# A change to a kernel

A Trainium2 kernel in raw Bass. Each change is traced through the code before it is run; then its result is given, and at the end why.

## The inputs

From the reference program:

~~~python
D_MODEL = 1024
BATCH = 1
SEQ = 256
DEPTH = 1
NORM_EPS = 1e-5
ATT_HEAD_DIM = 128
ATT_HEADS_PER_GROUP = 4
DILATED_GROUPS = ((128, 1), (512, 4), (2048, 16))
N_ATT_GROUPS = len(DILATED_GROUPS)
N_ATT_HEADS = N_ATT_GROUPS * ATT_HEADS_PER_GROUP
ATT_OUT_WIDTH = ATT_HEADS_PER_GROUP * ATT_HEAD_DIM
REL_BUCKETS = 32
REL_MAX_DIST = 2048
RET_HEADS = 4
RET_DK = 128
RET_DV = 256
RET_CHUNK = 128
ROPE_BASE = 10000.0
PROJ_SPLITS = (
    N_ATT_HEADS * ATT_HEAD_DIM, N_ATT_HEADS * ATT_HEAD_DIM, N_ATT_HEADS * ATT_HEAD_DIM,
    RET_HEADS * RET_DK, RET_HEADS * RET_DK,
    RET_HEADS * RET_DV, RET_HEADS * RET_DV,
    D_MODEL, D_MODEL,
)
PROJ_WIDTH = sum(PROJ_SPLITS)
PROJ_OFFSETS = tuple(int(v) for v in np.cumsum(PROJ_SPLITS)[:-1])
N_EXPERTS = 32
TOP_K = 4
D_EXPERT = 1024
SWIGLU_LIMIT = 7.0
SWIGLU_ALPHA = 1.702
MOE_BLOCK = 256
kernel_name = "hybrid_dilated_retention_moe_block"
_drawn_inputs = setup_inputs
def setup_inputs(seed: int = 0) -> dict:
    key = jax.random.key(seed)
    ks = jax.random.split(key, 16)
    D = D_MODEL
    nrm = jax.random.normal
    ret_w = RET_HEADS * RET_DV
    return {
        "x": nrm(ks[0], (BATCH, SEQ, D), jnp.float32),
        "norm_mix_g": 1.0 + 0.02 * nrm(ks[1], (DEPTH, D), jnp.float32),
        "w_in": nrm(ks[2], (DEPTH, D, PROJ_WIDTH), jnp.float32) * D ** -0.5,
        "rel_bias": 0.5 * nrm(ks[3], (REL_BUCKETS, N_ATT_HEADS), jnp.float32),
        "w_att_branch": nrm(ks[4], (DEPTH, ATT_OUT_WIDTH, D), jnp.float32) * ATT_OUT_WIDTH ** -0.5,
        "w_ret_branch": nrm(ks[5], (DEPTH, ret_w, D), jnp.float32) * ret_w ** -0.5,
        "w_out": nrm(ks[6], (DEPTH, D, D), jnp.float32) * D ** -0.5,
        "norm_ffn_g": 1.0 + 0.02 * nrm(ks[7], (DEPTH, D), jnp.float32),
        "w_router": nrm(ks[8], (DEPTH, D, N_EXPERTS), jnp.float32) * D ** -0.5,
        "b_router": 0.01 * nrm(ks[9], (DEPTH, N_EXPERTS), jnp.float32),
        "w1": nrm(ks[10], (DEPTH, N_EXPERTS, D, 2 * D_EXPERT), jnp.float32) * D ** -0.5,
        "b1": 0.01 * nrm(ks[11], (DEPTH, N_EXPERTS, 2 * D_EXPERT), jnp.float32),
        "w2": nrm(ks[12], (DEPTH, N_EXPERTS, D_EXPERT, D), jnp.float32) * D_EXPERT ** -0.5,
        "b2": 0.01 * nrm(ks[13], (DEPTH, N_EXPERTS, D), jnp.float32),
        "norm_final_g": 1.0 + 0.02 * nrm(ks[14], (D,), jnp.float32),
    }
def setup_inputs(seed=0):
    import zlib
    import numpy as np
    out = dict(_drawn_inputs(seed))
    spreads = {}
    factors = {'b1': 8.0, 'b2': 8.0, 'norm_final_g': 2.874}
    for name, (base, spread) in spreads.items():
        noise = np.random.default_rng([zlib.crc32(name.encode()), seed]).standard_normal(out[name].shape)
        drawn = base * np.exp(spread * noise) if base else spread * noise
        out[name] = jnp.asarray(drawn.astype(out[name].dtype))
    for name, factor in factors.items():
        out[name] = (out[name] * factor).astype(out[name].dtype)
    return out
~~~

## The kernel

This version passes the check below. Parts that the changes do not touch are left out, as marked.

~~~python
from contextlib import ExitStack
import numpy as np
import concourse.bass as bass
from concourse import mybir
ALU = mybir.AluOpType
ACT = mybir.ActivationFunctionType
AX = mybir.AxisListType
F32 = mybir.dt.float32
F32R = mybir.dt.float32r
BF16 = mybir.dt.bfloat16
I32 = mybir.dt.int32
U32 = mybir.dt.uint32
# ... lines 13 to 15 left out
KC = D // P
# ... lines 17 to 28 left out
N_EXP = 32
TOP_K = 4
F = 1024
CAP = 64
# ... lines 33 to 36 left out
W1_UNITS = 4
W1_ROWS = KC // W1_UNITS
W2_UNITS = 2
W2_ROWS = FQ // W2_UNITS
E_UNITS = W1_UNITS + W2_UNITS
PAIR_ROWS = 2 * W1_ROWS
UNIT_WORDS = W1_ROWS * 2 * F
RING = 10
TURN = 5
N_UNITS = N_EXP * E_UNITS
# ... lines 47 to 71 left out
    before = (p[:, None] < p[None, :]).astype(f)
# ... lines 73 to 91 left out
def hybrid_block_kernel(nc, x_in, g_mix, w_in, rel_bias, w_att, w_ret, w_out, g_ffn, w_router, b_router,
                        w1, b1, w2, b2, g_final, c_early, c_lasting, c_decay, c_onehot, c_mask, c_item,
                        c_expert, out):
    with ExitStack() as ctx:
        def sb(name, shape, dt=F32):
            return ctx.enter_context(nc.sbuf_tensor(name, shape, dt))
        def sem(name):
            return ctx.enter_context(nc.semaphore(name))
# ... lines 100 to 249 left out
        s_w0 = sem("first_weight_row_then_first_token_columns_high")
        s_rr = sem("ret_roots_done")
        s_rv = sem("ret_variances_ready")
        s_rsp = sem("residual_scale_parts_steps")
        s_h = sem("scaled_tokens_ready")
        s_ht = sem("normed_transposed")
        s_hte = sem("normed_transposed_high")
        s_htl = sem("normed_transposed_low")
        s_tabp = sem("bias_table_multiplied")
        s_tabd = sem("bias_table_ready")
        s_proje = sem("projection_stored")
        s_qkl = sem("query_key_low_sums_stored")
        s_qk = sem("queries_keys_stored")
        s_rotm = sem("swapped_pairs_landed")
        s_rotd = sem("rotary_done")
        s_sc = sem("scores_done")
        s_sce = sem("scores_stored")
        s_max = sem("maxima_ready")
        s_exp = sem("exps_done")
        s_norm = sem("probs_normed")
        s_pt = sem("probs_transposed")
        s_pte = sem("probs_transposed_stored")
        s_pv = sem("att_done")
        s_pvh = sem("att_high_stored")
        s_rs = sem("ret_scores_done")
        s_rse = sem("ret_scores_stored")
        s_ro = sem("ret_out_done")
        s_rg = sem("ret_gated")
        s_rt = sem("ret_transposed")
        s_rte = sem("ret_transposed_high")
        s_rtl = sem("ret_transposed_low")
        s_pvl = sem("att_low_stored")
        s_atg = sem("att_gated")
        s_mt = sem("merged_transposed")
        s_mg = sem("merged_ready")
        s_mh = sem("merged_high_parts")
        s_ml = sem("merged_low_parts")
        s_wo = sem("w_out_done")
        s_x2 = sem("residual_ready")
        s_r2 = sem("residual_scales_ready")
        s_slots0 = sem("first_tile_first_slots_ready")
        s_res = sem("residual_in_psum")
        s_xt = sem("x_transposed")
        s_xte = sem("first_tile_x_transposed_stored")
        s_lg = sem("logits_done")
        s_tk = sem("top_values_ready")
        s_tke = sem("gate_exps_done")
        s_mask = sem("routing_masks_ready")
        s_pos = sem("positions_done")
        s_table = sem("routing_tables_ready")
        s_bload = sem("biases_loaded")
        s_bias = sem("bias_parts_rounded")
        s_rest_b = sem("bias_rests_ready")
        s_fin = sem("final_ready")
        s_scattered = sem("scattered")
        s_wr = sem("router_scaled")
        s_hi = sem("residual_high_parts")
        s_rest = sem("residual_rests_ready")
        s_mid = sem("residual_middle_parts")
        s_xte1 = sem("second_tile_x_transposed_stored")
        s_lo = sem("residual_low_parts")
        s_bf = sem("bf16_tables_ready")
        class Steps:
            def __init__(self, name):
                self.w1_used = sem(f"{name}_w1_used")
                self.w2_used = sem(f"{name}_w2_used")
                self.sel1 = sem(f"{name}_first_bias_row_chosen")
                self.sel2 = sem(f"{name}_second_bias_row_chosen")
                self.slots = sem(f"{name}_slots_ready")
                self.wslots = sem(f"{name}_gated_slots_ready")
                self.gathered = sem(f"{name}_scales_then_tokens_gathered")
                self.scales = sem(f"{name}_scales_ready")
                self.x = sem(f"{name}_x_stored")
                self.g = sem(f"{name}_gate_clamped")
                self.sig = sem(f"{name}_sigmoid_done")
                self.act = sem(f"{name}_act_ready")
                self.at = sem(f"{name}_act_transposed")
                self.ate = sem(f"{name}_act_transposed_stored")
                self.ye = sem(f"{name}_y_stored")
                self.sw = sem(f"{name}_scatter_transposed")
# ... lines 330 to 337 stand in the diff
        s_used = sem("ring_units_used")
        s_xfirst = sem("first_rows_of_first_tokens_stored")
        s_extra1 = [sem(f"extra_w1_loaded{u}") for u in range(W1_UNITS)]
        s_extra2 = [sem(f"extra_w2_loaded{u}") for u in range(W2_UNITS)]
        def w1_part(n):
            return w1_flat[:, n * UNIT_WORDS:(n + 1) * UNIT_WORDS]
        def w2_part(n):
            return w2_flat[:, n * UNIT_WORDS:(n + 1) * UNIT_WORDS]
        ring = [w1_part(0), w1_part(1), w2_part(0), w2_part(1), two_behind_qk[:, 0:UNIT_WORDS],
                two_behind_qk[:, UNIT_WORDS:2 * UNIT_WORDS], A_QK[:, 0:UNIT_WORDS], behind_xb[:, :], w1_part(2), w1_part(3)]
        ring_pair = {0: w1_flat[:, 0:2 * UNIT_WORDS], 2: w2_flat[:, 0:2 * UNIT_WORDS], 4: two_behind_qk[:, :],
                     8: w1_flat[:, 2 * UNIT_WORDS:4 * UNIT_WORDS]}
        FIRST_PAIR = 26
        def hidden_columns(row, c):
            return row.rearrange("p (g q c j) -> p g c q j", g=2, c=2, j=W2_ROWS)[:, c // 2, c % 2]
        def w1_tile(flat):
            return flat.rearrange("p (j n) -> p j n", j=W1_ROWS)
        def w2_tile(flat):
            return flat.rearrange("p (j n) -> p j n", j=W2_ROWS)
        def w1_source(e, u):
            return w1_both(e, u)[:, u % 2 * W1_ROWS:(u % 2 + 1) * W1_ROWS, :]
        def w1_both(e, u):
            rows = PAIR_ROWS * P
            return w1[bass.ds(e, 1), u // 2 * rows:(u // 2 + 1) * rows, :].rearrange("e (p j) n -> p (e j) n", j=PAIR_ROWS)
        def w2_source(e, u):
            return w2_both(e)[:, u * W2_ROWS:(u + 1) * W2_ROWS, :]
        def w2_both(e):
            return w2[bass.ds(e, 1), :, :].rearrange("e (p j) n -> p (e j) n", j=FQ)
        HALF_UNITS = 3
        OUT_DONE = LAST_BRANCH + KC - 1
        def w1_number(e, u):
# ... lines 369 to 382 stand in the diff
        def load_w2(sp, e, u, n):
            flat, landed, _, _ = place(n)
            sp.dma_start(w2_tile(flat), w2_source(e, u)).then_inc(landed, 16)
# ... lines 386 to 392 stand in the diff
                        sp.dma_start(to[odd::2], source[odd::2]).then_inc(s_pair[n % RING // 2], 16)
                    continue
                for one in range(2):
                    if n + one >= RING + HALF_UNITS:
                        sp.wait_ge(s_used, used + n + one - RING + 1)
                        load_w1(sp, e, u + one, n + one)
        def load_expert_w2(sp, e, i, used):
            n = w2_number(i, 0)
            if n >= FIRST_PAIR and n % RING in ring_pair:
                to, source = ring_pair[n % RING].rearrange("p (j n) -> p j n", j=FQ), w2_both(e)
                sp.wait_ge(s_used, used + n + 1 - RING + 1)
                for odd in range(2):
                    sp.dma_start(to[odd::2], source[odd::2]).then_inc(s_pair[n % RING // 2], 16)
                return
            for u in range(W2_UNITS):
                sp.wait_ge(s_used, used + n + u - RING + 1)
                load_w2(sp, e, u, n + u)
        def rows_of(view):
            return view.rearrange("p (b q) -> p b q", q=P)
        def turned(view):
            return rows_of(view)[:, :, ::-1]
        def query_key_rows(g):
            return A_QK[:, g * 1024:(g + 1) * 1024].rearrange("p (c a q) -> p c a q", c=4, q=P)
        def by_row_pair(view):
            return view.rearrange("q (u p a b) -> q u a p b", p=P, a=2, b=W1_ROWS)
        def in_row_pairs(view):
            return view.rearrange("q (u a p b) -> q u a p b", p=P, a=2, b=W1_ROWS)
        def row_columns(view, k):
            return view.rearrange("q (u p b) -> q u b p", p=P, b=W1_ROWS)[:, k // W1_ROWS, k % W1_ROWS, :]
        def x_part(part, t):
            return x_parts[:, (0, 1, 2, 4, 5, 3)[2 * part + t], :]
        HALVES = [(t, h, slice(h * HALF, (h + 1) * HALF)) for t in range(TT) for h in range(2)]
        def unit_views(u):
            raw = win[u // UNITS % W_BUFS][:, 2 * (u % UNITS):2 * (u % UNITS) + 2, :]
            return raw, w_parts[:, u % UNITS, 0], w_parts[:, u % UNITS, 1]
        def branch_views(r):
            h, n = divmod(r, UNITS + 2)
            cols = slice(h * HALF, (h + 1) * HALF)
            raw = watt[:, 2 * n:2 * n + 2, cols] if n < 2 else wret[:, 2 * n - 4:2 * n - 2, cols]
            return raw, w_parts[:, r % UNITS, 0], w_parts[:, r % UNITS, 1]
        def wout_views(k):
            parts = w_parts[:, k if k < UNITS else k % 2, :, :, :].rearrange("p m a n -> p m (a n)")
            return wout[:, k, :], parts[:, 0], parts[:, 1]
        block = ctx.enter_context(nc.Block())
        @block.sync
        def _(sp):
            for t in range(TT):
                sp.dma_start(xb[:, t, :], x_in[t * P:(t + 1) * P, :]).then_inc(s_x[t], 16)
            for u in range(UNITS):
                rows = slice(2 * u * P, 2 * (u + 1) * P)
                sp.dma_start(win[0][:, 2 * u:2 * u + 2, :],
                             w_in[rows, GROUP_COLS[0]:GROUP_COLS[0] + HALF].rearrange("(k p) n -> p k n", p=P))\
                    .then_inc(s_quarter[u], 16)
            def load_win(g):
                if g >= W_BUFS:
                    sp.wait_ge(s_wl, UNITS * (g - W_BUFS + 1))
                for half in range(2):
                    src = w_in[half * HALF:(half + 1) * HALF, GROUP_COLS[g]:GROUP_COLS[g] + HALF]
                    sp.dma_start(win[g % W_BUFS][:, 4 * half:4 * half + 4, :],
                                 src.rearrange("(k p) n -> p k n", p=P)).then_inc(s_win[g % W_BUFS][half], 16)
            for g in range(1, 17):
                load_win(g)
                if g == 1:
                    sp.dma_start(lasting[:, P:5 * P], c_lasting[:, P:5 * P]).then_inc(s_last, 16)
                    sp.dma_start(rel_sb, rel_bias).then_inc(s_biasin, 16)
                    sp.dma_start(onehot_sb, c_onehot).then_inc(s_biasin, 16)
                    sp.dma_start(mask_sb, c_mask).then_inc(s_biasin, 16)
                    sp.dma_start(early, c_early).then_inc(s_early, 16)
                if g in (9, 10):
                    sp.wait_ge(s_bias, 12)
                    sp.wait_ge(s_tab, 16)
                    sp.wait_ge(s_qk, g - 2)
                    raw = A_QK[:, (g - 3) * 1024:(g - 2) * 1024]
                    for odd in range(2):
                        sp.dma_start(swapped[g - 9][odd::2, :], raw[1 - odd::2, :]).then_inc(s_rotm, 16)
                if g == 2:
                    for part in range(3):
                        rows = slice(part * N_EXP, (part + 1) * N_EXP)
                        sp.dma_start(bias_f[rows, 0:2 * F], b1).then_inc(s_bload, 16)
                        sp.dma_start(bias_f[rows, 2 * F:2 * F + D], b2).then_inc(s_bload, 16)
            sp.wait_ge(s_rs, RH)
            sp.dma_start(watt, w_att.rearrange("(k p) n -> p k n", p=P)).then_inc(s_watt, 16)
            load_win(17)
            sp.wait_ge(s_ro, TT)
            for half in range(2):
                sp.dma_start(wret[:, 4 * half:4 * half + 4, :],
                             w_ret[half * HALF:(half + 1) * HALF, :].rearrange("(k p) n -> p k n", p=P))\
                    .then_inc(s_wret, 16)
            load_win(18)
            sp.dma_start(wout[:, 0:5, :], w_out[0:5 * P, :].rearrange("(k p) n -> p k n", p=P)).then_inc(s_wouta, 16)
            sp.wait_ge(s_wl, UNITS * 18)
            load_w1(sp, 0, 1, 1)
            sp.wait_ge(s_wl, LAST_UNIT)
            load_w1(sp, 0, 0, 0)
            sp.wait_ge(s_wu, LAST_UNIT)
            for t in range(TT):
                sp.dma_start(xb[:, t, :], x_in[t * P:(t + 1) * P, :]).then_inc(s_x[t], 16)
            sp.dma_start(wout[:, 5:8, :], w_out[5 * P:D, :].rearrange("(k p) n -> p k n", p=P)).then_inc(s_woutb, 16)
            sp.wait_ge(s_wl, LAST_BRANCH)
            load_w1(sp, 0, 2, 2)
            load_w1(sp, 0, 3, 3)
            sp.wait_ge(s_wu, LAST_BRANCH)
            load_w1(sp, 1, 0, 4)
            load_w1(sp, 1, 1, 5)
            sp.wait_ge(s_mg, 2)
            load_w1(sp, 1, 2, 6)
            sp.wait_ge(s_wu, LAST_BRANCH + UNITS)
            load_w2(sp, 0, 1, 9)
            sp.wait_ge(s_wo, 3)
            load_w2(sp, 0, 0, 8)
            sp.wait_ge(s_x2, 2 * TT)
            load_w1(sp, 1, 3, 7)
            for u in range(HALF_UNITS):
                sp.wait_ge(s_wu, OUT_DONE + u + 1)
                sp.dma_start(w1_tile(ring[u])[:, 0, :], w1_source(2, u)[:, 0, :]).then_inc(s_pair[u // 2], 16)
                sp.wait_ge(s_used, u + 1)
                sp.dma_start(w1_tile(ring[u])[:, 1, :], w1_source(2, u)[:, 1, :]).then_inc(s_pair[u // 2], 16)
            for i in range(1, TURN):
                load_expert_w1(sp, i + 1, i + 1, 0)
                load_expert_w2(sp, i, i, 0)
            with sp.Fori(1, (N_EXP - 2) // TURN) as r:
                for i in range(TURN):
                    load_expert_w1(sp, r * TURN + i + 1, TURN + i + 1, (r - 1) * (TURN * E_UNITS))
                    load_expert_w2(sp, r * TURN + i, TURN + i, (r - 1) * (TURN * E_UNITS))
# ... lines 517 to 529 stand in the diff
                sp.dma_start(w2_tile(flat)[:, j, :], w2_source(N_EXP - 1, 1)[:, j, :]).then_inc(s_quarter[j], 16)
            sp.wait_ge(s_used, N_UNITS)
            sp.wait_ge(s_table, 1)
            n = sp.value_load(list_i[0:1, 0:1], min_val=0, max_val=MAX_EXTRA)
            with sp.If(n > 0):
                with sp.Fori(0, n) as i:
                    sp.wait_ge(s_scattered, i + N_EXP + 1)
                    e = sp.value_load(list_i[0:1, bass.ds(i + 32, 1)], min_val=0, max_val=N_EXP - 1)
                    for u in range(W1_UNITS):
                        sp.dma_start(w1_tile(w1_part(u)), w1_source(e, u)).then_inc(s_extra1[u], 16)
                    for u in range(W2_UNITS):
                        sp.dma_start(w2_tile(w2_part(u)), w2_source(e, u)).then_inc(s_extra2[u], 16)
            for n, (t, h, cols) in enumerate(HALVES):
                sp.wait_ge(s_fin, n + 1)
                sp.dma_start(out[t * P:(t + 1) * P, cols], xb[:, t, cols]).then_inc(s_out, 16)
            sp.wait_ge(s_out, 16 * 2 * TT)
        @block.gpsimd
        def _(pool):
            pool.memset(ones_bf[:, :], 1.0).then_inc(s_const, 1)
            pool.memset(warm, 1.0).then_inc(s_const, 1)
            pool.memset(eps_col, EPS).then_inc(s_const, 1)
            pool.wait_ge(s_last, 16)
            pool.tensor_copy(before_bf[:, :], lasting[:, P:2 * P]).then_inc(s_bf, 1)
            pool.wait_ge(s_bload, 96)
            for c in range(3):
                cols = slice(c * D, (c + 1) * D)
                if c:
                    pool.wait_ge(s_bias, 4 * c)
                pool.tensor_copy(bias[:, cols], bias_f[:, cols]).then_inc(s_bias, 1)
                for part in (1, 2):
                    rows = slice(part * N_EXP, (part + 1) * N_EXP)
                    pool.wait_ge(s_bias, 4 * c + part)
                    pool.tensor_tensor(bias_f[rows, cols], bias_f[rows, cols], bias[rows, cols], ALU.subtract)\
                        .then_inc(s_rest_b, 1)
                    pool.wait_ge(s_rest_b, 3 * c + part)
                    pool.tensor_copy(bias[rows, cols], bias_f[rows, cols]).then_inc(s_bias, 1)
                rows = slice(2 * N_EXP, 3 * N_EXP)
                pool.wait_ge(s_bias, 4 * c + 3)
                pool.tensor_tensor(bias_f[rows, cols], bias_f[rows, cols], bias[rows, cols], ALU.subtract)\
                    .then_inc(s_rest_b, 1)
                pool.wait_ge(s_rest_b, 3 * c + 3)
                pool.tensor_copy(bias[rows, cols], bias_f[rows, cols]).then_inc(s_bias, 1)
            pool.wait_ge(s_bias, 12)
            def rest_part(n):
                t, h, cols = HALVES[n]
                pool.wait_ge(s_hi, n + 1)
                pool.tensor_tensor(rest[:, t, cols], x2[:, t, cols], x_part(0, t)[:, cols], ALU.subtract).then_inc(s_rest, 1)
            def low_part(m):
                t, h, cols = HALVES[(2, 3, 0, 1)[m]]
                pool.wait_ge(s_mid, m + 1)
                pool.tensor_tensor(x_part(2, t)[:, cols], rest[:, t, cols], x_part(1, t)[:, cols], ALU.subtract)\
                    .then_inc(s_lo, 1)
            for n in range(4):
                rest_part(n)
            low_part(0)
            pool.wait_ge(s_r2, TT)
            pool.tensor_copy(rs_parts[:, 0, :], rstd).then_inc(s_rsp, 1)
            pool.wait_ge(s_rsp, 1)
            pool.tensor_tensor(rs_rest, rstd, rs_parts[:, 0, :], ALU.subtract).then_inc(s_rsp, 1)
            pool.wait_ge(s_rsp, 2)
            pool.tensor_copy(rs_parts[:, 1, :], rs_rest).then_inc(s_rsp, 1)
            pool.wait_ge(s_rsp, 3)
            pool.tensor_tensor(rs_parts[:, 2, :], rs_rest, rs_parts[:, 1, :], ALU.subtract).then_inc(s_rsp, 1)
            low_part(1)
            pool.wait_ge(main.x, 1)
            low_part(2)
            low_part(3)
            pool.wait_ge(s_lo, 2 * TT)
            pool.memset(sc_w, 0.0).then_inc(main.swe, 1)
            pool.memset(y_sb, 0.0).then_inc(main.ye, 1)
        @block.scalar
        def _(act):
            def store_projection(g):
                b = 2 * (g % 2)
                act.wait_ge(s_wu, UNITS * (g + 1))
                if g == 0:
                    act.activation(turned(A_QK[:, 0:1024]), rows_of(bank(b, 2)), ACT.Copy).then_inc(s_qk, 1)
                elif g < 8:
                    low_sums = ps[:, 2 * b:2 * b + 4, T:2 * T].rearrange("p c (a q) -> p c a q", q=P)
                    if g < GROUPS:
# ... lines 610 to 790 left out
            def store_act(s, i):
                act.wait_ge(s.at, i + 1)
# ... lines 793 to 803 left out
            act.wait_ge(main.at, N_EXP)
# ... lines 805 to 821 left out
        def _(pe):
# ... lines 823 to 829 left out
            def keep_busy(count):
                for _ in range(count):
# ... lines 832 to 881 left out
            def project_first():
                def products(u, w, tokens, opens, closes, rows=range(2)):
                    for kk in rows:
# ... lines 885 to 1034 left out
            def logits(t, ks):
                for k in ks:
                    rows = wr_sb[:, k, :].rearrange("p (a e) -> p a e", a=1).broadcast_to([P, 4, N_EXP])
                    mm = pe.matmul(ps[:, t, 0:P].rearrange("p (a e) -> p a e", a=4), xT[t][:, k, :], rows,
                                   start=(k == 0), stop=(k == KC - 1))
                return mm
            def fill(b, count):
                for _ in range(count):
# ... lines 1043 to 1106 left out
            def gather_first():
                pe.wait_ge(main.slots, 1)
                for part, (ready, count) in enumerate(((s_hi, 2 * TT), (s_mid, 2), (s_lo, 2))):
                    pe.wait_ge(ready, count)
# ... lines 1111 to 1114 left out
                        pe.wait_ge(s_rsp, 4)
                        for n in range(3):
                            scales = pe.matmul(ps[:, 3, 0:CAP], rs_parts[:, n, 1:2].broadcast_to([P, P]), s_one[:, 1, :],
                                               start=False, stop=(n == 2), skip_group_check=True)
                        scales.then_inc(main.gathered, 1)
                mm.then_inc(main.gathered, 1)
            def hidden_unit(flat, u, row_done=None):
                tile = w1_tile(flat)
                for j in range(W1_ROWS):
                    k = u * W1_ROWS + j
                    for c in range(4):
                        o = ps[CAP * (c % 2):CAP * (c % 2) + CAP, c // 2, :]
                        mm = pe.matmul(o, XT[:, k, :], hidden_columns(tile[:, j, :], c),
                                       start=(k == 0), stop=(k == KC - 1))
                    if j == 0 and row_done is not None:
                        mm.then_inc(row_done, 1)
                return mm
            def hidden_bias(s, i):
                pe.wait_ge(s.sel1, i + 1)
                for c in range(4):
                    o = ps[CAP * (c % 2):CAP * (c % 2) + CAP, c // 2, :]
                    pe.matmul(o, sel1[0:BIAS_ROWS, :], hidden_columns(bias[:, 0:2 * F], c), start=False, stop=False)
            def hidden(i, first, rounds=0, row_done=None, behind_unit=None):
                if row_done is None:
                    pe.wait_ge(main.x, i + 1)
                else:
                    pe.wait_ge(s_xfirst, 1)
                for u in range(W1_UNITS):
                    flat, landed, count, loads = place(first + u)
                    pe.wait_ge(landed, loads * rounds + count)
                    if u == 1 and row_done is not None:
                        pe.wait_ge(main.x, i + 1)
                    hidden_unit(flat, u, row_done if u < HALF_UNITS else None).then_inc(s_used, 1)
                    if u == (0 if row_done is None else 2):
                        hidden_bias(main, i)
                    if behind_unit is not None and u == behind_unit[0]:
                        behind_unit[1]()
            def hidden_extra(i):
                pe.wait_ge(extra.x, i + 1)
                for u in range(W1_UNITS):
                    pe.wait_ge(s_extra1[u], i * 16 + 16)
                    hidden_unit(w1_part(u), u).then_inc(extra.w1_used, 1)
                    if u == 0:
                        hidden_bias(extra, i)
            def transpose_act(s, i):
                pe.wait_ge(s.act, i + 1)
                for j in range(4):
                    mm = pe.transpose(ps[:, 2, j * P:(j + 1) * P], act_sb[:, j * P:(j + 1) * P], ident)
                mm.then_inc(s.at, 1)
            def transpose_slots(s, i):
                pe.wait_ge(s.wslots, i + 1)
                for t in range(TT):
                    mm = pe.transpose(ps[:, 2, t * P:(t + 1) * P], s_w[:, t, :], ident)
                mm.then_inc(s.sw, 1)
            def down_bias(s, i):
                pe.wait_ge(s.sel2, i + 1)
                pe.wait_ge(s.ate, i + 1)
                for c in range(2):
                    pe.matmul(ps[CAP * c:CAP * c + CAP, 3, :], sel2[0:BIAS_ROWS, :],
                              bias[:, 2 * F + c * HALF:2 * F + (c + 1) * HALF], start=True, stop=False)
            def down_row(flat, q):
                for c in range(2):
                    lhs = actT[:, (q % 4) * P + (q // 4) * CAP:(q % 4) * P + (q // 4) * CAP + CAP]
                    mm = pe.matmul(ps[CAP * c:CAP * c + CAP, 3, :], lhs,
                                   w2_tile(flat)[:, q % W2_ROWS, c * HALF:(c + 1) * HALF],
                                   start=False, stop=(q == FQ - 1))
                return mm
            def down_unit(flat, u):
                for q in range(u * W2_ROWS, (u + 1) * W2_ROWS):
                    mm = down_row(flat, q)
                return mm
            def project_down(i, first, rounds=0):
                down_bias(main, i)
                for u in range(W2_UNITS):
                    flat, landed, count, loads = place(first + u)
                    pe.wait_ge(landed, loads * rounds + count)
                    down_unit(flat, u).then_inc(s_used, 1)
                    if u == 0:
                        transpose_slots(main, i)
            def hidden_last():
# ... lines 1195 to 1201 stand in the diff
                        pe.wait_ge(main.swe, N_EXP - 1)
                        transpose_act(main, N_EXP - 2)
                        pe.wait_ge(main.ye, N_EXP - 1)
                        scatter_tile(0, sc_w, y_sb)
# ... lines 1206 to 1217 stand in the diff
            def last_row(flat, q):
                for c in range(2):
                    lhs = last_actT[:, (q % 4) * P + (q // 4) * CAP:(q % 4) * P + (q // 4) * CAP + CAP]
                    mm = pe.matmul(ps[CAP * c:CAP * c + CAP, 1, :], lhs,
                                   w2_tile(flat)[:, q % W2_ROWS, c * HALF:(c + 1) * HALF],
                                   start=False, stop=(q == FQ - 1))
                return mm
            def down_last():
                i = N_EXP - 1
                down_bias(main, i - 1)
                down_halves(0, i - 1, 0, down_row)
                transpose_slots(main, i - 1)
                pe.wait_ge(main.act, i + 1)
                for j in range(4):
                    mm = pe.transpose(ps[:, 0, j * P:(j + 1) * P], act_sb[:, j * P:(j + 1) * P], ident)
                mm.then_inc(main.at, 1)
                down_halves(1, i - 1, 1, down_row)
                pe.wait_ge(main.swe, i + 1)
                transpose_slots(main, i)
                pe.wait_ge(main.sel2, i + 1)
                pe.wait_ge(main.ate, i + 1)
                for c in range(2):
                    pe.matmul(ps[CAP * c:CAP * c + CAP, 1, :], sel2[0:BIAS_ROWS, :],
                              bias[:, 2 * F + c * HALF:2 * F + (c + 1) * HALF], start=True, stop=False)
                down_halves(2, i, 0, last_row)
                flat = ring[w2_number(i, 1) % RING]
                for j in range(W2_ROWS):
                    pe.wait_ge(s_quarter[j], 32)
                    mm = last_row(flat, W2_ROWS + j)
                mm.then_inc(s_used, 1)
            def project_down_extra(i):
                down_bias(extra, i)
                for u in range(W2_UNITS):
                    pe.wait_ge(s_extra2[u], i * 16 + 16)
                    down_unit(w2_part(u), u).then_inc(extra.w2_used, 1)
                    if u == 0:
                        transpose_slots(extra, i)
            def scatter_tile(t, weights, y):
                for c in range(2):
                    rows = slice(CAP * c, CAP * c + CAP)
                    mm = pe.matmul(bank(4 + 2 * t + c), weights[rows, t * P:(t + 1) * P], y[rows, :], start=False,
                                   stop=True, skip_group_check=True)
                return mm
            def scatter(s, i):
                pe.wait_ge(s.ye, i + 1)
                pe.wait_ge(s.swe, i + 1)
                for t in range(TT):
                    mm = scatter_tile(t, sc_w, y_sb)
                mm.then_inc(s_scattered, 1)
            def scatter_last():
                scatter_tile(0, sc_w, y_sb)
                pe.wait_ge(main.ye, N_EXP + 1)
                pe.wait_ge(main.swe, N_EXP + 1)
                scatter_tile(0, last_sc, last_y).then_inc(s_first, 1)
                scatter_tile(1, last_sc, last_y).then_inc(s_scattered, 1)
            def second_scales():
                pe.wait_ge(main.slots, 2)
                gather_scales().then_inc(main.gathered, 1)
            fill(0, 6)
            gather_first()
            fill(0, 6)
            pe.wait_ge(s_bias, 12)
            hidden(0, w1_number(0, 0), row_done=s_wu, behind_unit=(2, second_scales))
            pe.wait_ge(s_lo, 2 * TT)
            gather(main, 1, scaled=True)
            pe.wait_ge(main.scales, 2)
# ... lines 1284 to 1290 stand in the diff
                        pe.wait_ge(main.swe, i + 1)
                        transpose_act(main, i)
                    hidden(i + 1, w1_number(k + 1, 0), rounds, behind_unit=(0, transpose_previous))
                    pe.wait_ge(main.ate, i + 1)
                    pe.wait_ge(main.ye, i + 1)
                    gather(main, i + 2)
                    scatter(main, i)
                    pe.wait_ge(main.x, i + 3)
                    project_down(i, w2_number(k, 0), rounds)
            pe.wait_ge(s_table, 1)
            n = pe.value_load(list_i[0:1, 0:1], min_val=0, max_val=MAX_EXTRA)
            hidden_last()
            down_last()
            scatter_last()
            with pe.If(n > 0):
                with pe.Fori(0, n) as i:
                    gather(extra, i)
                    hidden_extra(i)
                    transpose_act(extra, i)
                    project_down_extra(i)
                    scatter(extra, i)
        @block.vector
        def _(dve):
            chain = [0]
            def link(ins):
                chain[0] += 1
                ins.then_inc(s_dve, 1)
                dve.wait_ge(s_dve, chain[0])
            def root_mean_square():
                dve.wait_ge(s_root, 1)
                link(dve.reciprocal(rstd, rstd))
            def low(u):
                raw, hi, lo = unit_views(u)
                dve.wait_ge(s_wh, u + 1)
                dve.tensor_tensor(lo, raw, hi.bitcast(F32), ALU.subtract).then_inc(s_wl, 1)
            root_mean_square()
            def scale_tokens(t, cols):
                return dve.tensor_scalar(xn[:, t, cols], xb[:, t, cols], rstd[:, t:t + 1], None, ALU.mult)
            def low_tokens(b):
                dve.wait_ge(s_hte, b + 1)
                for c in range(2 * b, 2 * b + 2):
                    last = dve.scalar_tensor_tensor(hT_lo[:, c, :], ps[:, 4 + b, (c % 2) * T:(c % 2 + 1) * T],
                                                    gmix_col[:, c:c + 1], hT_hi[:, c, :].bitcast(F32),
                                                    ALU.mult, ALU.subtract)
                last.then_inc(s_htl, 1)
            for b in range(2):
                for t in range(TT):
                    last = scale_tokens(t, slice(2 * b * P, 2 * (b + 1) * P))
                last.then_inc(s_h, 1)
                if b == 0:
                    dve.wait_ge(s_gt, 1)
                    dve.tensor_copy(gmix_col, ps[:, 3, 0:KC]).then_inc(s_gcol, 1)
            scale_tokens(0, slice(HALF, D)).then_inc(s_h, 1)
            low(0)
            dve.wait_ge(s_gcol, 1)
            dve.wait_ge(s_h, 3)
            dve.wait_ge(s_ha, 1)
            for b in range(4):
                low_tokens(b)
                if b < 3:
                    low(b + 1)
            def store_queries_keys(g):
                sums = ps[:, 4 * (g % 2):4 * (g % 2) + 4, 0:T].rearrange("p c (a q) -> p c a q", q=P)
                if g < GROUPS:
                    sums = sums[:, :, :, ::-1]
                dve.wait_ge(s_qkl, g)
                dve.tensor_tensor(query_key_rows(g), sums, query_key_rows(g), ALU.add).then_inc(s_qk, 1)
            for u in range(3):
                low(UNITS + u)
            dve.wait_ge(s_tabp, 1)
            dve.tensor_tensor(tab_sb, ps[0:N_ATT_HEADS, 2, 0:384], mask_sb, ALU.add).then_inc(s_tabd, 1)
            low(UNITS + 3)
            for g in range(1, 8):
                for u in range(UNITS - 1):
                    low((g + 1) * UNITS + u)
                store_queries_keys(g)
                low((g + 1) * UNITS + UNITS - 1)
            for u in range(9 * UNITS, 10 * UNITS):
                low(u)
            cos4 = cosT.rearrange("p (a t) -> p a t", a=1).broadcast_to([P, 4, T])
# ... lines 1371 to 1563 left out
            def store_scales(s, i, scale):
                dve.wait_ge(s.gathered, i * 2 + 1)
                rows = ps[:, 3, 0:CAP].rearrange("p (a s) -> p a s", a=1).broadcast_to([P, KC, CAP])
                dve.tensor_tensor(scale, rows, gain_of_row, ALU.mult).then_inc(s.scales, 1)
# ... lines 1568 to 1574 left out
            for n, rows in enumerate((slice(0, W1_ROWS), slice(W1_ROWS, KC))):
                count = rows.stop - rows.start
                scaled = dve.tensor_tensor(first_scale[:, rows, :], scale_row.broadcast_to([P, count, CAP]),
                                           gain_of_row[:, rows, :], ALU.mult)
# ... lines 1579 to 1584 left out
                dve.tensor_tensor(XT[:, rows, :], bank(2).rearrange("p (k s) -> p k s", k=KC)[:, rows, :],
                                  first_scale[:, rows, :], ALU.mult).then_inc(main.x if n else s_xfirst, 1)
# ... lines 1587 to 1631 left out
            def hidden_done(i):
                dve.wait_ge(s_used, i * E_UNITS + 2 * W1_UNITS - E_UNITS)
            def down_done(i):
                dve.wait_ge(s_used, i * E_UNITS + W1_UNITS + E_UNITS)
            def activate(s, i, stored=None, scaled=False):
                dve.tensor_scalar(gl, bank(0), LIMIT, None, ALU.min).then_inc(s.g, 1)
                dve.tensor_scalar(ul, bank(1), LIMIT, -LIMIT, ALU.min, ALU.max).then_inc(s.chain, 1)
                if stored is not None and not scaled:
# ... lines 1640 to 1643 left out
                if stored is not None:
# ... lines 1645 to 1659 left out
            dve.wait_ge(s_used, W1_UNITS)
# ... lines 1661 to 1686 left out
            with dve.If(n > 0):
# ... lines 1688 to 1690 left out
                with dve.Fori(0, n) as i:
# ... lines 1692 to 1698 left out
                    dve.wait_ge(extra.w1_used, i * W1_UNITS + W1_UNITS)
# ... lines 1700 to 1735 left out
~~~

## The check

Each version is built for the chip and then run in the instruction-level simulator with its race detector on. The run must end, and the outputs must be finite and agree with the reference within bounds. A version can fail by a data race, a semaphore race, a deadlock, NaN or inf, wrong values, a read of memory that it has not written, or a refusal by the build. The simulator fills memory that was never written with NaN and refuses most reads of bytes that still belong to an earlier tile.

## Change 1, to the kernel above

~~~diff
--- before.py
+++ after.py
@@ -330,8 +330,9 @@
                 self.swe = sem(f"{name}_scatter_stored")
                 self.chain = sem(f"{name}_vector_steps")
         main, extra = Steps("main"), Steps("extra")
-        s_w2half = [sem(f"late_half_unit_loaded{n}") for n in range(6)]
-        s_late = [sem(f"last_w1_unit_loaded{n}") for n in range(2)]
+        s_w2half = [sem(f"late_second_half_unit_loaded{n}") for n in range(3)]
+        s_late = sem("second_unit_of_last_expert_loaded")
+        s_apart = [sem(f"unit_of_fifth_expert_loaded{n}") for n in range(2)]
         s_first = sem("first_tile_scattered")
         s_pair = [sem(f"ring_pair_loaded{j}") for j in range(RING // 2)]
         s_odd = sem("ring_unit_loaded_behind_xb")
@@ -369,14 +370,28 @@
             return u if e == 0 else W1_UNITS + E_UNITS * (e - 1) + u
         def w2_number(e, u):
             return W1_UNITS + E_UNITS * e + W1_UNITS + u if e < N_EXP - 1 else N_UNITS - W2_UNITS + u
-        def place(n):
+        def apart(n):
+            fifth = n >= W1_UNITS and (n - W1_UNITS) // E_UNITS % TURN == TURN - 1 and (n - W1_UNITS) % E_UNITS < W1_UNITS
+            return fifth or n >= w1_number(N_EXP - 1, 0)
+        def landing(n):
             at = n % RING
             if at == RING - 3:
-                return ring[at], s_odd, 16 * (n // RING + 1), 1
-            if at == RING - 4:
-                return ring[at], s_pair[at // 2], 16 * (n // RING + 1), 1
-            halves = (2, 1, 0, 0, 0)[at // 2] if n >= RING else 0
-            return ring[at], s_pair[at // 2], 32 * (n // RING + 1) + 16 * halves, 2
+                return s_odd
+            if n == w1_number(N_EXP - 1, 1):
+                return s_late
+            if apart(n) and n % 2:
+                return s_apart[0 if at == RING - 1 else 1]
+            return s_pair[at // 2]
+        def landed_count(n):
+            joined = landing(n) is landing(n - n % 2) and landing(n) is landing(n - n % 2 + 1)
+            count = 0
+            for m in range((n - n % 2 + 1 if joined else n) + 1):
+                if landing(m) is landing(n):
+                    count += 32 if RING <= m < RING + HALF_UNITS else 16
+            return count
+        def place(n):
+            turn = TURN * E_UNITS
+            return ring[n % RING], landing(n), landed_count(n), (landed_count(n + turn) - landed_count(n)) // 16
         def load_w1(sp, e, u, n):
             flat, landed, _, _ = place(n)
             sp.dma_start(w1_tile(flat), w1_source(e, u)).then_inc(landed, 16)
@@ -386,7 +401,7 @@
         def load_expert_w1(sp, e, i, used):
             for u in range(0, W1_UNITS, 2):
                 n = w1_number(i, u)
-                if u == 0 and n >= FIRST_PAIR and n % RING in ring_pair:
+                if n >= FIRST_PAIR and n % RING in ring_pair and not apart(n):
                     to, source = ring_pair[n % RING].rearrange("p (j n) -> p j n", j=PAIR_ROWS), w1_both(e, u)
                     sp.wait_ge(s_used, used + n + 1 - RING + 1)
                     for odd in range(2):
@@ -517,13 +532,13 @@
             for u in range(W1_UNITS):
                 n = w1_number(N_EXP - 1, u)
                 sp.wait_ge(s_used, n - RING + 1)
-                sp.dma_start(w1_tile(ring[n % RING]), w1_source(N_EXP - 1, u)).then_inc(s_late[u] if u < 2 else place(n)[1], 16)
+                sp.dma_start(w1_tile(ring[n % RING]), w1_source(N_EXP - 1, u)).then_inc(landing(n), 16)
             for n, (e, u) in enumerate(((N_EXP - 2, 0), (N_EXP - 2, 1), (N_EXP - 1, 0))):
                 sp.wait_ge(s_used, w2_number(e, u) - RING + 1)
                 flat = ring[w2_number(e, u) % RING]
                 for h in range(2):
                     rows = slice(h * W2_ROWS // 2, (h + 1) * W2_ROWS // 2)
-                    sp.dma_start(w2_tile(flat)[:, rows, :], w2_source(e, u)[:, rows, :]).then_inc(s_w2half[2 * n + h], 16)
+                    sp.dma_start(w2_tile(flat)[:, rows, :], w2_source(e, u)[:, rows, :]).then_inc(s_w2half[n] if h else landing(w2_number(e, u)), 16)
             sp.wait_ge(s_used, N_UNITS - 1 - RING + 1)
             for j in range(W2_ROWS):
                 flat = ring[(N_UNITS - 1) % RING]
@@ -1195,7 +1210,7 @@
                 pe.wait_ge(main.x, N_EXP)
                 for u in range(W1_UNITS):
                     flat, landed, count, _ = place(w1_number(N_EXP - 1, u))
-                    pe.wait_ge(*((s_late[u], 16) if u < 2 else (landed, count)))
+                    pe.wait_ge(landed, count)
                     hidden_unit(flat, u).then_inc(s_used, 1)
                     if u == 0:
                         hidden_bias(main, N_EXP - 1)
@@ -1206,12 +1221,13 @@
                     if u == 1:
                         scatter_tile(1, sc_w, y_sb).then_inc(s_scattered, 1)
             def down_halves(n, e, u, row):
-                flat = ring[w2_number(e, u) % RING]
+                number = w2_number(e, u)
+                flat = ring[number % RING]
                 for h in range(2):
                     if n == 2 and h == 1:
                         pe.wait_ge(main.ye, N_EXP)
                         scatter_tile(1, sc_w, y_sb).then_inc(s_scattered, 1)
-                    pe.wait_ge(s_w2half[2 * n + h], 16)
+                    pe.wait_ge(*((s_w2half[n], 16) if h else (landing(number), landed_count(number))))
                     for j in range(h * W2_ROWS // 2, (h + 1) * W2_ROWS // 2):
                         mm = row(flat, u * W2_ROWS + j)
                 mm.then_inc(s_used, 1)
@@ -1284,7 +1300,7 @@
             fill(3, 8)
             pe.wait_ge(s_res, 2 * TT)
             with pe.Fori(0, (N_EXP - 2) // TURN) as r:
-                rounds = r * (16 * TURN * E_UNITS // RING)
+                rounds = r * 16
                 for k in range(TURN):
                     i = r * TURN + k
                     def transpose_previous():
~~~

### Trace

1. Hunks in order.
   - Semaphores: `s_w2half` goes from 6 to 3, `s_late` from a list of 2 to one, and `s_apart` (2) is new.
   - `place` is rebuilt from `apart`, `landing` and `landed_count`. It touches the semaphore and target of the ring units other than 191.
   - `load_expert_w1`: pair loads are now also allowed for u=2, and never for units that are `apart`.
   - Last-expert loads on sync: W1 units increment `landing(n)`. The first halves of three W2 units increment `landing(...)`, the second halves `s_w2half[n]`.
   - `hidden_last`: all four units wait `(landed, count)`.
   - `down_halves`: h=0 waits on `landing(number)`, h=1 on `s_w2half[n]` at 16.
   - `rounds` becomes `r * 16`.

2. Numbering. `w1_number` gives 0-3, 4-7, 10-13, 16-19, 22-25, 28-31, 34-37, ..., 178-181 (e=30), 184-187 (e=31). `w2_number` gives 8,9; 14,15; 20,21; 26,27; 32,33; ...; 182,183; 188,189; 190,191. PE order is hidden(0), hidden(1), down(0), hidden(2), ..., down(29), `hidden_last`, `down_last`, so `s_used` counts units in numeric order.

3. `apart(n)`. (n-4)//6 % 5 == 4 with (n-4)%6 < 4 selects 28-31, 58-61, ..., 178-181, plus everything from 184 up. Units 0 and 1 would give (-1)%5 = 4, but `n >= W1_UNITS` excludes them. The slots of 28-31 are 8, 9, 0, 1, and since 30 % 10 = 0 every fifth expert has the same slots. So 29, 59, ... land on `s_apart[0]`, and 31, 61, ... on `s_apart[1]`. 28 lands on `s_pair[4]` and 30 on `s_pair[0]`.

4. Do the initial increments agree with `landed_count`? Sync loads 1, 0, 2, 3, 4, 5, 6, 9, 8, 7 through `load_w1`/`load_w2`, 16 each. Unit 0 is joined with 1: its wait is `s_pair[0]` at 32, so both have landed. The halves of units 10, 11, 12 use `s_pair[u // 2]`, two increments of 16 each, and `RING <= m < RING + HALF_UNITS` counts 32 for exactly those. Unit 10 waits 32+64 = 96, and unit 12 waits 32+32+16 = 80. The removed formula gives 64+32 and 64+16, the same numbers.

5. Is the increment per turn right? `loads` is the difference of two counts 30 units apart, divided by 16. In the loop n runs over 4 to 33.
   - `s_pair[1]`, `s_pair[2]`: 6 units a turn, 96r.
   - `s_pair[3]`, `s_odd`: 3 units, 48r.
   - `s_pair[4]`: slot 8 three times, slot 9 three times less unit 29, so 5 units, 80r.
   - `s_pair[0]`: likewise 5, since 31 is apart.
   - `s_apart`: 1 unit, 16r.

   Could the double counting of 10-12 spoil a difference? For n from 4 to 9 the semaphores are `s_pair[2]`, `s_pair[3]`, `s_odd` and `s_pair[4]`, none touched by units 10-12. For n=10 or 11 the joined count already ends at 11, and for 12 or 13 at 13, so the extra sits in both counts. Units 0-3 would get an odd `loads`, but `hidden(0, ...)` uses `rounds=0`.

6. First, middle and last trips, by hand. r=0, k=4: unit 28 waits `s_pair[4]` for 8, 9, 18, 19, 28 = 80, unit 29 `s_apart[0]` at 16. r=3, k=4: unit 118 waits 80+240 = 320; the loads with slot 8 up to 118 are 12, and with slot 9 up to 109 there are 11 less 29, 59, 89 = 8. 20*16 = 320 agrees. r=5: unit 179 waits 16+80 = 96, which is the sixth increment of `s_apart[0]`. The largest unit in the loop is 183, so the `n >= 184` branch never breaks the period.

7. Sync side. Its Python part loads experts 2-5; only n=28 and 30 reach `FIRST_PAIR`, and both are apart, so they load singly. The loop uses local numbers 34-61 with `used = (r-1)*30`. Pairs are 34 (slot 4), 40 (0), 42 (2), 48 (8), 52 (2), 54 (4); 36 and 46 have slot 6 and stay single. 58 and 60 are apart and single. `load_w1` calls `place(n)`, whose `landing` has period 30 here, so a static semaphore serves every r. Each pair gives two DMAs of 16 on one `s_pair`, equal to the 32 counted.

8. Does the u=2 pair fetch the right rows into the right slot? `w1_both(e, 2)` starts at row 512 with PAIR_ROWS=4 per partition. `w1_source` takes rows u%2*2 to u%2*2+2 of the same view. The ring pair as `p (j n)` with j=4 puts j=0,1 in the even slot and j=2,3 in the odd slot: slots 2,3 are `w2_flat`'s two parts and slots 8,9 are `w1_part(2)`, `w1_part(3)`. Even and odd partition halves cover all 128. Layout closes.

9. Can the pair overwrite a unit still being read? For 42 the wait is `used + n + 1 - RING + 1` = 34, so units 0-33 have been used, and slot 3's tenant was 33. The increment of `s_used` hangs on the last matmul of the unit, and the Trainium skill (TensorE) states that matmuls complete in program order. Can the later wait lock? PE reaches 33 with units loaded earlier in sync's order, so no cycle arises.

10. Can a wait be met by the wrong increment? The Trainium skill (DMA) warns that two DMAs in flight sharing one semaphore may fill each other's count.
    - Joined units wait for the total of both, so mixing does no harm.
    - Alone on its semaphore: 28 on `s_pair[4]`. The next increments, for 38 and 39, are issued after `s_used` reaches 30, hence after 28 was waited for and used. Before it, 18 and 19 had both been waited for by unit 18, and the load of 28 waits for `s_used` at 19.
    - 30 on `s_pair[0]`: issued at `s_used` 21, after unit 20 waited for both 20 and 21. The next pair, 40/41, waits for 32.
    - Unit 21's own wait has a threshold already reached at unit 20's wait, so the increment from 30 cannot be needed.
    - 29 then 59, and 31 then 61, are a whole turn apart.
    - 36 then 46 on `s_pair[3]`: 46 waits for `s_used` 37.

11. Last expert. Unit 184: `s_pair[2]`, load behind `s_used` 175. Unit 174 waited jointly for 174 and 175, so nothing older is in flight. It is not joined with 185 because `landing(185)` is `s_late`. Count: 18 rows of two, plus one, 37*16 = 592, matching the increments. 185 waits `s_late` at 16. 186 waits 19*16 = 304 on `s_pair[3]`, as the removed formula had; 187 waits 304 on `s_odd`.

12. Late halves. 188's first half is one increment on `s_pair[4]`: slot 8 has 19, slot 9 has 18 less 6 apart = 12, so 31*16 = 496, and only the first half is counted. 189's first half is the seventh increment of `s_apart[0]`, 112, loaded after `s_used` 180, so 179 was used. 190's first half goes to `s_pair[0]` after `s_used` 181; 180 had waited there. Second halves use `s_w2half[0..2]`, one increment each, PE waits 16. 191 never uses its `landing`: its rows still wait `s_quarter[j]` at 32. `landed_count(190)` is not joined since 191 maps to `s_apart[1]`, so no phantom increment is expected.

13. Names and limits. `s_late`, `s_apart` and `s_w2half` are made before `landing` is called, and `is` compares the same handles. `place(187)` computes a count for unit 217, but only as arithmetic. Semaphores fall from 8 to 6 in this group, so the change brings the kernel no nearer to their limit. Any use of `s_late` or `s_w2half` in left-out lines cannot be seen; the printed sync and PE uses are all converted.

14. Weighing. Counts, periods, rows and buffer reuse agree everywhere tested. The riskiest new access is the u=2 pair load such as 42/43, closed by `sp.wait_ge(s_used, used + n + 1 - RING + 1)`; the riskiest wait is 188's on shared `s_pair[4]`, closed by `landing(189)` being `s_apart[0]` and by the `s_used` wait ahead of the load. The forecast is that the version passes.

Verdict before the run: it passes the check (chance of passing: 91 in 100).

### Result

The version passed the check.

## Why change 1 passed

A near version failed with a semaphore race:

~~~text
SemaphoreRace: PE (I-3757) waits for semaphore $240 unit_of_fifth_expert_loaded1 >= 96, which can be met by SP (I-439) (incremented it to 96) and also by SP (I-458) (incremented it to 112): on hardware the wait may pass after either.
~~~

From that version to this one:

~~~diff
--- before.py
+++ after.py
@@ -331,5 +331,6 @@
                 self.chain = sem(f"{name}_vector_steps")
         main, extra = Steps("main"), Steps("extra")
-        s_w2half = [sem(f"late_half_unit_loaded{n}") for n in range(6)]
+        s_w2half = [sem(f"late_second_half_unit_loaded{n}") for n in range(3)]
+        s_late = sem("second_unit_of_last_expert_loaded")
         s_apart = [sem(f"unit_of_fifth_expert_loaded{n}") for n in range(2)]
         s_first = sem("first_tile_scattered")
@@ -377,4 +378,6 @@
             if at == RING - 3:
                 return s_odd
+            if n == w1_number(N_EXP - 1, 1):
+                return s_late
             if apart(n) and n % 2:
                 return s_apart[0 if at == RING - 1 else 1]
@@ -536,5 +539,5 @@
                 for h in range(2):
                     rows = slice(h * W2_ROWS // 2, (h + 1) * W2_ROWS // 2)
-                    sp.dma_start(w2_tile(flat)[:, rows, :], w2_source(e, u)[:, rows, :]).then_inc(s_w2half[2 * n + h], 16)
+                    sp.dma_start(w2_tile(flat)[:, rows, :], w2_source(e, u)[:, rows, :]).then_inc(s_w2half[n] if h else landing(w2_number(e, u)), 16)
             sp.wait_ge(s_used, N_UNITS - 1 - RING + 1)
             for j in range(W2_ROWS):
@@ -1219,10 +1222,11 @@
                         scatter_tile(1, sc_w, y_sb).then_inc(s_scattered, 1)
             def down_halves(n, e, u, row):
-                flat = ring[w2_number(e, u) % RING]
+                number = w2_number(e, u)
+                flat = ring[number % RING]
                 for h in range(2):
                     if n == 2 and h == 1:
                         pe.wait_ge(main.ye, N_EXP)
                         scatter_tile(1, sc_w, y_sb).then_inc(s_scattered, 1)
-                    pe.wait_ge(s_w2half[2 * n + h], 16)
+                    pe.wait_ge(*((s_w2half[n], 16) if h else (landing(number), landed_count(number))))
                     for j in range(h * W2_ROWS // 2, (h + 1) * W2_ROWS // 2):
                         mm = row(flat, u * W2_ROWS + j)
~~~

The easiest place to break was W1 unit 185, the last expert's second. It is `apart`, odd and in slot 5, so without `if n == w1_number(N_EXP - 1, 1):` / `return s_late` it falls to `s_apart[1]`. Units 31, 61, 91, 121, 151 and 181 put that semaphore at 16 to 96, and PE waits for 181 at 16 + 5*16 = 96. The load of 185 is held only by `sp.wait_ge(s_used, n - RING + 1)`, that is 176. PE may not yet have passed its wait for 181 then, and 181 itself may not have landed, so the increment of 185 is ordered after neither and can raise the semaphore to 112.

The near version's message names exactly those values, 96 and 112, on `unit_of_fifth_expert_loaded1`. That its two SP increments are the loads of 181 and 185 follows from the code.

The rule comes from the message (a wait must not also be met by an increment that it does not count and that is ordered neither after the wait nor after the increments it counts) and the skill's DMA page (two DMAs in flight sharing a semaphore can fill each other's count).

The other reused semaphores are safe. The load of 189 needs `s_used` 180, so 179 is used; 188 needs 179, so 178 is used; 190 needs 181, so 180 is used. Unit 184 needs 175, by when unit 174 has waited for 174 and 175 together.

On a chip. No chip run of this version is shown, and a pass in the simulator leaves that open.

The trace in hindsight. The forecast was right. Steps 11 and 12 decided it, by checking the end of the ring against `s_used`. Step 11 records that 185 has `s_late` to itself, but nowhere is it set against 181, the collision that line prevents; step 14 names 42/43 and 188 as riskiest instead. Step 7 is false where it says "only n=28 and 30 reach `FIRST_PAIR`": in that Python part W2 units 26 and 32 reach it too, and 32, in slot 2, is loaded as a pair. Its account of the loop is also short: the local numbers run to 63, not 61, and the W2 pairs 38, 44, 50 and 62 are missing from its list. The counts 96, 80, 320, 592, 304, 496 and 112 recount correctly. Step 13's doubt about left-out uses of the renamed semaphores is settled by the build and run.

To carry over. When ring loads are moved onto shared semaphores, check for each load that the wait for the previous increments on that semaphore, or those increments themselves, are behind the consumer count that releases the load, unless one wait takes the total of both, as for joined units; above all where the last units leave the periodic pattern.
